# A change to a kernel

A Trainium2 kernel in raw Bass. Each change is traced through the code before it is run; then its result is given, and at the end why.

## The inputs

From the reference program:

~~~python
D_MODEL = 1024
BATCH = 1
SEQ = 1024
DEPTH = 2
N_HEADS = 8
HEAD_DIM = 64
ATT_WIDTH = N_HEADS * HEAD_DIM
POOL_GROUPS = 4
POOL_WIDTH = D_MODEL - ATT_WIDTH
POOL_GROUP_DIM = POOL_WIDTH // POOL_GROUPS
POOL_WINDOWS = (2, 4, 8, 16)
MIX_WIDTH = ATT_WIDTH + POOL_WIDTH
IN_WIDTH = 3 * ATT_WIDTH + POOL_WIDTH
DILATED_BRANCHES = ((128, 1), (512, 4), (2048, 16))
ROT_DIM = HEAD_DIM // 4
ROPE_THETA = 500000.0
N_EXPERT_GROUPS = 4
EXPERTS_PER_GROUP = 4
N_EXPERTS = N_EXPERT_GROUPS * EXPERTS_PER_GROUP
TOP_K_IN_GROUP = 2
D_EXPERT = D_MODEL // 4
RMS_EPS = 1e-6
NEG_INF = -1e30
kernel_name = "hybrid_dilated_attn_pool_hiermoe"
_drawn_inputs = setup_inputs
def setup_inputs(seed: int = 0) -> dict:
    key = jax.random.key(seed)
    ks = jax.random.split(key, 16)
    f32 = jnp.float32
    nrm = lambda k, shape: jax.random.normal(k, shape, dtype=f32)
    return {
        "x": nrm(ks[0], (BATCH, SEQ, D_MODEL)),
        "norm1_gain": 1.0 + 0.02 * nrm(ks[1], (DEPTH, D_MODEL)),
        "w_in": nrm(ks[2], (DEPTH, D_MODEL, IN_WIDTH)) * D_MODEL ** -0.5,
        "q_norm_gain": 1.0 + 0.02 * nrm(ks[3], (DEPTH, HEAD_DIM)),
        "k_norm_gain": 1.0 + 0.02 * nrm(ks[4], (DEPTH, HEAD_DIM)),
        "w_pool": nrm(ks[5], (DEPTH, POOL_GROUPS, POOL_GROUP_DIM, POOL_GROUP_DIM)) * POOL_GROUP_DIM ** -0.5,
        "pool_scale": 1.0 + 0.02 * nrm(ks[6], (DEPTH, POOL_WIDTH)),
        "w_out": nrm(ks[7], (DEPTH, MIX_WIDTH, D_MODEL)) * MIX_WIDTH ** -0.5,
        "norm2_gain": 1.0 + 0.02 * nrm(ks[8], (DEPTH, D_MODEL)),
        "w_group": nrm(ks[9], (DEPTH, D_MODEL, N_EXPERT_GROUPS)) * D_MODEL ** -0.5,
        "b_group": 0.01 * nrm(ks[10], (DEPTH, N_EXPERT_GROUPS)),
        "w_router": nrm(ks[11], (DEPTH, D_MODEL, N_EXPERTS)) * D_MODEL ** -0.5,
        "b_router": 0.01 * nrm(ks[12], (DEPTH, N_EXPERTS)),
        "w_gate": nrm(ks[13], (DEPTH, N_EXPERTS, D_MODEL, D_EXPERT)) * D_MODEL ** -0.5,
        "w_up": nrm(ks[14], (DEPTH, N_EXPERTS, D_MODEL, D_EXPERT)) * D_MODEL ** -0.5,
        "w_down": nrm(ks[15], (DEPTH, N_EXPERTS, D_EXPERT, D_MODEL)) * D_EXPERT ** -0.5,
    }
def setup_inputs(seed=0):
    import zlib
    import numpy as np
    out = dict(_drawn_inputs(seed))
    spreads = {}
    factors = {'q_norm_gain': 6.743, 'k_norm_gain': 8.0, 'b_group': 2.873, 'b_router': 4.261}
    for name, (base, spread) in spreads.items():
        noise = np.random.default_rng([zlib.crc32(name.encode()), seed]).standard_normal(out[name].shape)
        drawn = base * np.exp(spread * noise) if base else spread * noise
        out[name] = __import__('jax').numpy.asarray(drawn.astype(out[name].dtype))
    for name, factor in factors.items():
        out[name] = (out[name] * factor).astype(out[name].dtype)
    return out
~~~

## The kernel

This version passes the check below. Parts that the changes do not touch are left out, as marked.

~~~python
import math
from contextlib import ExitStack
import numpy as np
import concourse.bass as bass
from concourse import mybir
P = 128
DEPTH, SEQ, D = 2, 1024, 1024
HEADS, HD = 8, 64
ATT = HEADS * HD
NG, GD = 4, 128
POOL_WINDOWS = (2, 4, 8, 16)
BRANCHES = ((128, 1), (512, 4), (2048, 16))
ROT, THETA = HD // 4, 500000.0
EG, EPG = 4, 4
NE, FE = EG * EPG, 256
EPS = 1e-6
NEG = -1e30
T = SEQ // P
K = D // P
PAIRS = HEADS // 2
BLOCKS = (2 * SEQ - NE) // P + NE
ROWS = BLOCKS * P
NR = EG + NE
C_MASK, C_ID, C_LOW, C_ONE = 0, SEQ, SEQ + P, SEQ + 2 * P
# ... lines 25 to 35 left out
G1, G2, PSC = 0, K, 2 * K
ROWS_A = HEADS * T
GQK = 2 * K + NG
BIAS_R = GQK + 2 * HD
NPAR = BIAS_R + NR
# ... lines 41 to 43 left out
OUT_ROWS = SEQ + ROWS
BIAS = BLOCKS
def shape_constants():
    c = np.zeros((P, C_ALL), np.float32)
    row = np.arange(P)[:, None]
    dist = (T - 1) * P + row - np.arange(SEQ)[None, :]
# ... lines 50 to 52 left out
    c[:, C_MASK:C_MASK + SEQ] = np.where(count > 0, np.log(np.maximum(count, 1)), NEG)
# ... lines 54 to 57 left out
    ang = np.arange(SEQ, dtype=np.float32)[:, None] * inv_freq.astype(np.float32)[None, :]
# ... lines 59 to 69 left out
    c[:, C_SPARE:C_SPARE + 32] = SEQ + 1 + P * np.minimum(np.arange(32), BLOCKS - 1)[None, :] + row
# ... lines 71 to 73 left out
def trunk(nc, x, norm1_gain, w_in, q_norm_gain, k_norm_gain, w_pool, pool_scale, w_out,
# ... lines 75 to 80 left out
    with ctx:
# ... lines 82 to 86 left out
        token_rows = nc.dram_tensor("token_rows", (SEQ, D), f32, kind="Internal").ap()
        xr_start = -(-nc.sbuf_base // 32) * 32
        xr = sb("x_res", [P, T, D])
        PAD = 16
        AT_V = 4 * K * 512
        AT_U = AT_V + T * ATT
        AT_K = AT_U + NG * (PAD + SEQ)
        AT_Q = AT_K + 4 * SEQ
        big_start = -(-nc.sbuf_base // 32) * 32
        big = sb("big", [P, AT_Q + 4 * SEQ])
# ... lines 97 to 100 left out
        uT = big[:, AT_U:AT_K].rearrange("p (g s) -> p g s", g=NG)
        kT_r = big[:, AT_K:AT_Q]
        qT_r = big[:, AT_Q:AT_Q + 4 * SEQ]
# ... lines 104 to 109 left out
        par = sb("par", [P, NPAR])
        wr_all = sb("wr_all", [P, DEPTH * K * NR + P])
        wpool = sb("wpool", [P, NG, GD])
        st = sb("st", [P, 160])
        gate_w = sb("gate_w", [P, 2, T])
        row_tok = sb("row_tok", [P, 32], i32)
        block_e = sb("block_e", [P, 32], i32)
        start_i = sb("start_i", [P, NE + 1], i32)
# ... lines 118 to 124 stand in the diff
        list_bits = A[:, 7744:7840].bitcast(i32).rearrange("p (k b) -> p k b", k=3)
        list_gate = A[:, 7840:7872]
        row_dst = A[:, 7872:7904].bitcast(i32)
        raw_in = [u_flat.rearrange("p (k n) -> p k n", k=K), W[:, 3, :, :], kT_r.rearrange("p (k n) -> p k n", k=K),
                  u_flat.rearrange("p (k n) -> p k n", k=K)]
        w_in_hi = [part(f"w_in_hi{i}", 2 * i * K * 512, K * 512) for i in range(2)]
# ... lines 131 to 139 left out
        assert AT_E + SLOTS * E_ALL <= AT_Q + 4 * SEQ
# ... lines 141 to 153 left out
        u_nat = A[:, 7168:7680].rearrange("p (g c) -> p g c", g=NG)
        H1 = 3 * SEQ
        AT_H1 = 4 * K * 512 - H1
        q_parts = [part("q_parts0", AT_A, SEQ), part("q_parts1", AT_H1, SEQ)]
        k_high = [part("k_high0", AT_A + 4096, SEQ), part("k_high1", AT_H1 + SEQ, SEQ)]
        k_low = [part("k_low0", AT_A + 5120, SEQ), part("k_low1", AT_H1 + 2 * SEQ, SEQ)]
        att = kT_r.rearrange("p (a t c) -> p a t c", a=PAIRS, c=P)
        prT = ring(2048, SEQ, inner=P)
        pr = [A[:, at:at + SEQ] for at in (1024, 6144, 7168)]
        xs2 = ring(2048, D)
        h2T = ring(4096, D, inner=P)
        in_row = [A[:, 6144:6656].bitcast(f16).rearrange("p (t r) -> p t r", r=P),
                  wpool[:, :, :].rearrange("p g c -> p (g c)").bitcast(f16).rearrange("p (t r) -> p t r", r=P)]
# ... lines 167 to 205 left out
        pooled = sem("pooled")
# ... lines 207 to 210 left out
        s_done = sem("s_done")
# ... lines 212 to 221 left out
        pm_done = sem("pm_done")
        poolT_ready = sem("poolT_ready")
# ... lines 224 to 257 left out
        gu_split = sem("gu_split")
# ... lines 259 to 264 left out
        dn_done = sem("dn_done")
# ... lines 266 to 269 left out
        s_passed = sem("s_passed")
        def upto(l, per_layer, n):
            return l * per_layer + n + BIAS
# ... lines 273 to 280 left out
        s_wpool = sem("s_wpool")
# ... lines 282 to 313 left out
        def block_steps(eng, used, body, maybe, skip):
# ... lines 315 to 319 left out
            def group(t, m, n):
                with eng.If(used > t):
# ... lines 322 to 342 left out
        SURE = (2 * SEQ // P - 1) // RING
        SPARE = BLOCKS - 2 * SEQ // P
# ... lines 345 to 357 left out
        for name, n in (("lg", T * NR), ("M", T * NE), ("Ms", T * NE), ("OH", 2 * T * NE), ("rank", NR), ("goh", EG),
                        ("rel", 2 * T), ("rb", 2 * T), ("row", 4), ("pick", 4 * NE), ("ge", T * EG), ("ee", T * EG),
                        ("gm", T), ("gs", T), ("pt", T), ("dm", T), ("e2", T), ("rd", T), ("m12", 2 * T),
                        ("te", NE), ("start", NE), ("blk", 2 * T)):
# ... lines 362 to 369 left out
        def R(name, inner=None):
            return places[name].rearrange("p (a b) -> p a b", b=inner) if inner else places[name]
        ROW_PARAMS = ((norm1_gain, G1, K), (norm2_gain, G2, K), (pool_scale, PSC, NG))
        block = ctx.enter_context(nc.Block())
        @block.sync
        def _(sp):
# ... lines 376 to 380 left out
            def load_in(l, i, c):
                win = w_in[ds(l, 1), :, :].rearrange("a (k p) n -> p (a k) n", p=P)
                for g in range(2):
                    k = slice(g * K // 2, (g + 1) * K // 2)
                    sp.dma_start(raw_in[i][:, k, :], win[:, k, c * 512:(c + 1) * 512]).then_inc(s_win[i][g], 16)
# ... lines 386 to 388 left out
            load_in(0, 1, 2)
            sp.dma_start(cst[:, C_ID + P:C_ALL], consts[:, C_ID + P:C_ALL]).then_inc(s_cst, 16)
            for l in range(DEPTH):
                for src, at, n in ((q_norm_gain, GQK, HD), (k_norm_gain, GQK + HD, HD), (b_group, BIAS_R, EG),
                                   (b_router, BIAS_R + EG, NE)):
                    sp.dma_start(par_all[:, l, at:at + n], src[l, :].partition_broadcast(P)).then_inc(s_par, 16)
            sp.wait_ge(s_ms, 2)
            with sp.Fori(0, DEPTH) as l:
# ... lines 397 to 410 stand in the diff
                    for i in range(RING):
                        sp.wait_ge(s_xg[i], l * (16 * USES[i]))
                        sp.sem_inc(s_passed, 1)
                    for t in range(2, 2 + RING):
                        sp.dma_start(xr[:, t, :], out[t * P:(t + 1) * P, :]).then_inc(s_again[t], 16)
                    for t in range(2, 2 + RING):
# ... lines 417 to 419 left out
                    sp.sem_inc(s_passed, 1)
# ... lines 421 to 425 left out
                sp.wait_ge(pm_done, upto(l, 2 * NG, 0))
                sp.sem_inc(s_passed, 1)
                sp.wait_ge(gates_listed, upto(l, 1, 0))
                sp.sem_inc(s_passed, 1)
                sp.dma_start(wpool[:, :, :], w_pool[ds(l, 1), :, :, :].rearrange("a g c e -> c (a g) e"))\
                    .then_inc(s_wpool, 16)
                sp.wait_ge(rows_t, 1)
                sp.wait_ge(x_ready, upto(l, T, T))
                load_in(l, 2, 1)
                sp.wait_ge(win_split, upto(l, 8, 2))
                load_in(l, 3, 3)
# ... lines 437 to 449 left out
                    sp.dma_start(w_dn[slot],
                                 w_down.rearrange("l e (k p) f -> p (l e) k f", p=P)[:, ds(l * NE + e, 1), :, :]
                                 .rearrange("p a k f -> p (a k) f")).then_inc(s_dn[slot], 16)
                def report_gu(e):
                    sp.wait_ge(s_gu[slot_of(e)], l * (32 * (NE // SLOTS)) + 32 * (e // SLOTS + 1))
                    sp.sem_inc(gu_loaded, 1)
# ... lines 456 to 462 stand in the diff
                    load_gu(e)
                    load_dn(e)
                report_gu(0)
                report_dn(0)
                sp.wait_ge(op_done, upto(l, T, T))
                for e in range(2, SLOTS):
# ... lines 469 to 474 left out
                sp.sem_inc(s_passed, 1)
                for e in range(SLOTS, NE + 2):
                    if e < NE:
                        ended = sp.value_load(start_i[0:1, e - SLOTS + 1:e - SLOTS + 2], min_val=0, max_val=BLOCKS)
                        sp.wait_ge(gu_split, upto(l, 2 * BLOCKS, 2 * ended))
                        sp.sem_inc(s_passed, 1)
# ... lines 481 to 484 left out
                    if d >= SLOTS:
                        ended = sp.value_load(start_i[0:1, d - SLOTS + 1:d - SLOTS + 2], min_val=0, max_val=BLOCKS)
                        sp.wait_ge(dn_done, upto(l, BLOCKS, ended))
                        sp.sem_inc(s_passed, 1)
# ... lines 489 to 492 left out
                with sp.If(l < DEPTH - 1):
                    ended = sp.value_load(start_i[0:1, NE - 3:NE - 2], min_val=0, max_val=BLOCKS)
                    sp.wait_ge(dn_done, upto(l, BLOCKS, ended))
                    load_in((l + 1) % DEPTH, 0, 0)
        @block.gpsimd
        def _(pool):
# ... lines 499 to 502 left out
            for s in (x_ready, pooled, wo_split):
# ... lines 504 to 521 left out
            with pool.Fori(0, DEPTH) as l:
                ch.restart()
                pool.wait_ge(t_evac, upto(l, 3 * T, 3 * T))
                sA = W[:, 2, :, :].rearrange("p k n -> p (k n)")[:, 0:PAD + SEQ]
                sB = W[:, 2, :, :].rearrange("p k n -> p (k n)")[:, 1280:1280 + PAD + SEQ]
                pool.wait_ge(z_done, upto(l, 4 * T, 4 * T))
                pool.sem_inc(s_passed, 1)
                nc.gpsimd.memset(sA[:, 0:PAD], 0.0)
                nc.gpsimd.memset(uT[:, :, 0:PAD], 0.0)
                ch.link(nc.gpsimd.memset(sB[:, 0:PAD], 0.0))
                def pool_group(g):
                    win = POOL_WINDOWS[g]
                    u = uT[:, g, :]
                    src, step, bufs = u, 1, [sA, sB]
                    while step < win:
                        dst = bufs[0]
                        bufs.reverse()
                        ch.link(nc.gpsimd.tensor_tensor(out=dst[:, PAD:], in0=src[:, PAD:],
                                                        in1=src[:, PAD - step:PAD + SEQ - step], op=ALU.add))
# ... lines 541 to 543 left out
                    ch.link(nc.gpsimd.tensor_tensor(out=src[:, PAD:PAD + n], in0=src[:, PAD:PAD + n],
                                                    in1=cst[:, C_INV:C_INV + n], op=ALU.mult))
                    ch.link(nc.gpsimd.tensor_scalar(src[:, PAD + n:], src[:, PAD + n:], 1.0 / win, None, ALU.mult))
                    ins = nc.gpsimd.tensor_tensor(out=u[:, PAD:], in0=src[:, PAD:], in1=u[:, PAD:],
                                                  op=ALU.subtract)
                    ins.then_inc(pooled, 1)
                    pool.wait_ge(pooled, upto(l, NG, g + 1))
                    pool.sem_inc(s_passed, 1)
                for g in range(NG):
# ... lines 553 to 561 left out
                for h in range(2):
                    pool.wait_ge(s_wout[h], (l + 1) * 16)
                    pool.sem_inc(s_passed, 1)
                split_out(0, 0, K * 512).then_inc(wo_split, 1)
                split_out(1, 0, K * 512 - H1)
                pool.wait_ge(s_done, upto(l, 16 * PAIRS, 16 * PAIRS))
                pool.sem_inc(s_passed, 1)
                split_out(1, K * 512 - H1, K * 512).then_inc(wo_split, 1)
                pool.wait_ge(rows_known, upto(l, 1, 1))
                for i in range(2):
                    pool.wait_ge(s_tok[i], (l + 1) * (16 * (T // 2)) + 1)
                    pool.sem_inc(s_passed, 1)
                def load_rows(j, slot, m):
                    if not first(j):
                        pool.wait_ge(xtm_done, upto(l, BLOCKS, j - RING + 1))
                        pool.wait_ge(s_xg[slot], l * (16 * USES[slot]) + 16 * m)
                        pool.sem_inc(s_passed, 1)
                    pool.indirect_dma_start(
                        out=xg[slot], out_offset=None, in_=token_rows,
                        in_offset=bass.IndirectOffsetOnAxis(ap=row_tok[:, j:j + 1], axis=0),
                        bounds_check=SEQ - 1, oob_is_err=False).then_inc(s_xg[slot], 16)
                def add_rows(j):
                    pool.wait_ge(may_add, j + 1)
                    pool.wait_ge(y0_ready, upto(l, BLOCKS, j + 1))
                    pool.sem_inc(s_passed, 1)
                    pool.wait_ge(y1_ready, upto(l, BLOCKS, j + 1))
                    pool.sem_inc(s_passed, 1)
# ... lines 589 to 592 left out
                pool.sem_inc(s_passed, 1)
# ... lines 594 to 600 left out
                pool.sem_inc(s_passed, 1)
# ... lines 602 to 604 left out
        def _(a_):
# ... lines 606 to 630 left out
            def first_gain(l):
                sc.activation(par[:, G1:G1 + K], par_flat[:, ds(l * NPAR + G1, K)], ACT.Copy).then_inc(gain_in, 1)
# ... lines 633 to 642 left out
            with a_.Fori(0, DEPTH) as l:
                ch.restart()
                a_.wait_ge(x_ready, upto(l, T, 1))
                sc.activation(par[:, K:NPAR], par_flat[:, ds(l * NPAR + K, NPAR - K)], ACT.Copy).then_inc(params, 1)
                def evac_turned(h, t, n):
                    at = tile_of(h * T + t) * P
                    dst, bank = ((qT[:, :, at:at + P], 6), (kT[:, :, at:at + P], 6),
                                 (uT[:, :, PAD + at:PAD + at + P], 7))[n]
# ... lines 651 to 654 left out
                def q_top(p, a):
                    own, other = heads(a)
                    sc.activation(q_parts[a][own, :], qT[own, p, :], ACT.Copy).then_inc(q_high_in, 1)
                def k_top(p, a, c=slice(0, SEQ)):
                    own, other = heads(a)
                    sc.activation(k_high[a][own, c], kT[own, p, c], ACT.Copy).then_inc(k_high_in, 1)
                def k_other(p, a):
                    own, other = heads(a)
                    sc.activation(k_high[a][other, :], kT[own, p, :], ACT.Copy).then_inc(k_copied, 1)
                def in_act(t, par_, h):
# ... lines 665 to 684 left out
                    if h and last(t, T):
                        a_.wait_ge(t_evac, upto(l, 3 * T, 3 * T - 2))
                        k_top(0, 0, slice(P, SEQ))
# ... lines 688 to 705 left out
                def exp(m):
                    i, b = m % T, m % 2
                    nk = (i + 1) * P
                    a_.wait_ge(sm_ready, upto(l, ROWS_A, m + 1))
# ... lines 710 to 712 left out
                def att_evac(p):
                    for h in range(2):
                        a_.wait_ge(at_done, upto(l, 2 * PAIRS, p * 2 + h + 1))
                        sc.activation(attT[:, p, h * 512:(h + 1) * 512], ps[:, 4 + h, :], ACT.Copy).then_inc(at_ev, 1)
                exp(0)
                for m in range(ROWS_A):
# ... lines 719 to 722 left out
                    a_.wait_ge(pt0_done, upto(l, ROWS_A, m + 1))
                    if m >= 2:
                        a_.wait_ge(pv_done, upto(l, ROWS_A, m - 1))
# ... lines 726 to 729 left out
                    if n == 0:
                        a_.wait_ge(s_done, upto(l, ROWS_A, p * 16))
# ... lines 732 to 736 left out
                    if p < PAIRS - 1:
                        if n == 10:
                            k_other(p + 1, 0)
                        if n == 8:
                            a_.wait_ge(s_done, upto(l, ROWS_A, p * 16 + 8))
# ... lines 742 to 750 left out
                def cat_high(t, par_):
# ... lines 752 to 754 left out
                    sc.activation(cat_hi[par_][:, 4:8, :], poolT[:, :, ds(t * P, P)], ACT.Copy).then_inc(cat_top, 1)
                a_.wait_ge(at_ev, upto(l, 2 * PAIRS, 2 * PAIRS))
                a_.wait_ge(pv_done, upto(l, 16 * PAIRS, 16 * PAIRS))
                a_.wait_ge(poolT_ready, upto(l, 2 * NG, 2 * NG))
# ... lines 759 to 779 left out
                def moe_down(t, slot, m):
                    a_.wait_ge(dn_done, upto(l, BLOCKS, t + 1))
                    if not first(t):
                        a_.wait_ge(s_add, upto_added(l, t))
                        a_.sem_inc(s_passed, 1)
# ... lines 785 to 807 left out
                def maybe_down(t, slot, m):
                    with a_.If(used > t):
                        a_.wait_ge(silu_done, upto(l, BLOCKS, t + 1))
                        a_.wait_ge(aT_ready, upto(l, BLOCKS, t + 1))
                        if not last(t, BLOCKS):
                            a_.wait_ge(gu_split, upto(l, 2 * BLOCKS, 2 * t + (4 if near_end(t, BLOCKS) else 5)))
# ... lines 814 to 816 left out
                        a_.sem_inc(s_passed, 1)
# ... lines 818 to 822 left out
                def maybe_act(t, slot, m):
                    with a_.If(used > t):
# ... lines 825 to 840 left out
                a_.sem_inc(s_passed, 1)
                used = a_.value_load(start_i[0:1, NE:NE + 1], min_val=2 * SEQ // P, max_val=BLOCKS)
                e1 = expert_of(1)
                for i in range(2):
                    a_.wait_ge(s_tok[i], (l + 1) * (16 * (T // 2)) + 1)
                    a_.sem_inc(s_passed, 1)
                a_.wait_ge(s_base, (l + 1) * (16 * T))
                a_.sem_inc(s_passed, 1)
# ... lines 849 to 859 left out
                block_steps(a_, used, moe_act, maybe_act, skip_act)
# ... lines 861 to 872 left out
        def _(dve):
            ve = nc.vector
            ch = Chain(dve, s_dve)
            for s in (staged, win_split, r_ready, hT_ready, var_ready, zqk_free, qk_ready, sm_ready, pt1_ev, o_ev,
                      poolT_ready, cat_ready, x_upd, xs2_ready, h2T_ready, logits, ge_ready, dm_ready, chosen, placed, located, rows_known, routed,
                      xgT_ready, a_ready, y0_ready, gate_parts, gu_split):
                dve.sem_inc(s, BIAS)
            ch.link(ve.memset(wr_all[:, DEPTH * K * NR:], 0.0))
            def rsqrt(ss, sd, r, tmp, scale):
                ch.link(ve.tensor_scalar(tmp, ss, scale, EPS, ALU.mult, ALU.add))
                ch.link(ve.reciprocal(r, sd))
                ch.link(ve.tensor_tensor(out=tmp, in0=tmp, in1=r, op=ALU.mult))
                ch.link(ve.tensor_tensor(out=tmp, in0=tmp, in1=r, op=ALU.mult))
                ch.link(ve.tensor_scalar(tmp, tmp, -0.5, 1.5, ALU.mult, ALU.add))
                ch.link(ve.tensor_tensor(out=r, in0=tmp, in1=r, op=ALU.mult))
            def times_gain(dst, gain, banks, waited):
                for h in range(2):
                    ins = ve.tensor_tensor(out=dst[:, 4 * h:4 * h + 4, :],
                                           in0=ps[:, banks + h, :].rearrange("p (a c) -> p a c", c=P),
                                           in1=spread(gain[:, 4 * h:4 * h + 4], P), op=ALU.mult)
# ... lines 893 to 897 left out
            def gain1(l, n):
                dve.wait_ge(xt_done, upto(l, TURNS, turns_to(n)))
                hi, lo = hT_hi[tile_of(n) % 2], hT_lo[tile_of(n) % 2]
                for h in range(2):
                    ins = ve.tensor_tensor(out=hi[:, 4 * h:4 * h + 4, :],
                                           in0=ps[:, h, :].rearrange("p (a c) -> p a c", c=P),
                                           in1=spread(par[:, G1 + 4 * h:G1 + 4 * h + 4], P), op=ALU.mult)
                ch.link(ins)
                for k in range(K):
                    ins = ve.scalar_tensor_tensor(out=lo[:, k, :], in0=ps[:, k // 4, (k % 4) * P:(k % 4 + 1) * P],
                                                  scalar=par[:, G1 + k:G1 + k + 1], in1=hi[:, k, :].bitcast(f32),
                                                  op0=ALU.mult, op1=ALU.subtract)
# ... lines 910 to 917 left out
            def first_q_low(l):
                dve.wait_ge(q_high_in, upto(l, 2 * PAIRS, 1))
                ve.tensor_tensor(out=q_parts[0][HD:P, :], in0=qT[0:HD, 0, :],
# ... lines 921 to 936 left out
            def norm_qk(l, t, par_, h):
# ... lines 938 to 940 left out
                ch.link(ve.tensor_scalar(st[:, 16:24], st[:, 16:24], 1.0 / HD, EPS, ALU.mult, ALU.add))
# ... lines 942 to 946 left out
                ch.link(ve.tensor_tensor(out=tmp, in0=var, in1=r, op=ALU.mult))
                ch.link(ve.tensor_tensor(out=tmp, in0=tmp, in1=r, op=ALU.mult))
                ch.link(ve.tensor_scalar(tmp, tmp, -0.5 * scale, 1.5 * scale, ALU.mult, ALU.add))
                ch.link(ve.scalar_tensor_tensor(out=r, in0=tmp, scalar=st[:, 128 + tile_of(n):129 + tile_of(n)], in1=r,
                                                op0=ALU.mult, op1=ALU.mult))
# ... lines 952 to 956 left out
                ve.tensor_tensor(out=z, in0=ps[:, 2 + 2 * par_, :].rearrange("p (h c) -> p h c", c=HD),
                                 in1=spread(r, HD), op=ALU.mult).then_inc(zqk_free, 1)
                dve.wait_ge(zqk_free, upto(l, 2 * T, n + 1))
                g = par[:, GQK + HD * h:GQK + HD * (h + 1)].unsqueeze(1).to_broadcast([P, HEADS, HD])
                ch.link(ve.tensor_tensor(out=z, in0=z, in1=g, op=ALU.mult))
# ... lines 962 to 964 left out
                ve.tensor_tensor(out=rope[:, 0, :, :], in0=z[:, :, 0:ROT], in1=table(C_COS, 0, ROT), op=ALU.mult)
                ve.tensor_tensor(out=rope[:, 1, :, 0:half], in0=z[:, :, half:ROT], in1=table(C_SIN, 0, half), op=ALU.mult)
                ch.link(ve.tensor_tensor(out=rope[:, 1, :, half:ROT], in0=z[:, :, 0:half],
                                         in1=table(C_SIN, half, half), op=ALU.mult))
# ... lines 969 to 980 left out
            with dve.Fori(0, DEPTH) as l:
# ... lines 982 to 984 left out
                def k_lower(p, a, n, c=slice(0, SEQ)):
                    own = slice(HD * a, HD * (a + 1))
                    dve.wait_ge(k_high_in, upto(l, 2 * PAIRS + 1, n))
                    return ve.tensor_tensor(out=k_low[a][own, c], in0=kT[own, p, c],
                                            in1=k_high[a][own, c].bitcast(f32), op=ALU.subtract)
                def first_copy(c):
                    return ve.tensor_copy(k_high[0][HD:P, c], kT[0:HD, 0, c])
                def q_low(p, a, n):
                    own, other = slice(HD * a, HD * (a + 1)), slice(HD * (1 - a), HD * (2 - a))
                    dve.wait_ge(q_high_in, upto(l, 2 * PAIRS, n + 1))
                    ve.tensor_tensor(out=q_parts[a][other, :], in0=qT[own, p, :],
                                     in1=q_parts[a][own, :].bitcast(f32), op=ALU.subtract)
                for n, c in enumerate((slice(P, SEQ), slice(0, P))):
# ... lines 998 to 1003 left out
                def mask(m):
                    n, i, b = m % 16, m % T, m % 2
                    nk = (i + 1) * P
                    if m >= 3:
# ... lines 1008 to 1010 left out
                        else:
                            dve.wait_ge(pt0_done, upto(l, ROWS_A, j + 1))
                    dve.wait_ge(s_done, upto(l, ROWS_A, m + 1))
                    dve.sem_inc(s_passed, 1)
                    ve.tensor_tensor_reduce(
                        out=pr[m % 3][:, 0:nk], in0=ps[:, 2 * b:2 * b + 2, :].rearrange("p a c -> p (a c)")[:, 0:nk],
                        in1=cst[:, C_MASK + SEQ - nk:C_MASK + SEQ], scale=-1.0, scalar=3.0e38, op0=ALU.add,
                        op1=ALU.min, accum_out=st[:, 64 + n:65 + n]).then_inc(sm_ready, 1)
                def half_evac(m):
                    i, b = m % T, m % 2
                    dve.wait_ge(pt1_done, upto(l, 8 * PAIRS, 4 * (m // T) + i - 3))
                    if m >= 2:
                        dve.wait_ge(pv_done, upto(l, ROWS_A, m - 1))
                    ve.tensor_copy(prT[b][:, 4:i + 1, :], ps[:, 5, 0:(i - 3) * P]
                                   .rearrange("p (a c) -> p a c", c=P)).then_inc(pt1_ev, 1)
                def over_sum(hd):
                    p, a = hd // 2, hd % 2
                    den, r = st[:, 80 + T * a:80 + T * (a + 1)], st[:, 112 + T * a:112 + T * (a + 1)]
                    dve.wait_ge(p_ready, upto(l, ROWS_A, T * hd + T))
                    ch.link(ve.reciprocal(r, den))
                    dve.wait_ge(pv_done, upto(l, ROWS_A, T * hd + T))
# ... lines 1032 to 1037 stand in the diff
                for m in range(ROWS_A):
                    p, n = m // 16, m % 16
                    if m + 2 < ROWS_A:
                        mask(m + 2)
                    if m % T >= 4:
# ... lines 1043 to 1048 stand in the diff
                            q_low(q, a, 2 * q + a)
# ... lines 1050 to 1060 stand in the diff
                    if 0 < t < T - 1:
                        dve.wait_ge(ranked, upto(l, T, t))
                    ve.scalar_tensor_tensor(out=R("lg", NR)[:, ds(t, 1), :],
                                            in0=ps[:, 6 + par_, 0:NR].unsqueeze(1),
                                            scalar=st[:, 8 + par_:9 + par_] if last(t, T) else 1.0,
                                            in1=par[:, BIAS_R:BIAS_R + NR].unsqueeze(1), op0=ALU.mult,
                                            op1=ALU.add).then_inc(logits, 1)
                def gain2(t, par_):
                    dve.wait_ge(xt2_done, upto(l, T, t + 1))
                    if last(t, T):
                        times_gain(h2T[par_], par[:, G2:G2 + K], 4, h2T_ready)
                    else:
                        ve.tensor_copy(h2T[par_], ps[:, 4:6, :].rearrange("p a (k n) -> p (a k) n", n=P)).then_inc(h2T_ready, 1)
                def cat_low(t, par_):
                    dve.wait_ge(cat_top, upto(l, T, t + 1))
                    for c, src in ((0, attT), (4, poolT)):
# ... lines 1077 to 1087 left out
                def choose(t):
# ... lines 1089 to 1095 left out
                    tt(R("beats", 32), R("beats", 32),
                       cst[:, C_BEATS:C_BEATS + 32].unsqueeze(1).to_broadcast([P, NR // 4, 32]), ALU.mult)
# ... lines 1098 to 1101 left out
                    ve.scalar_tensor_tensor(out=R("M", NE)[:, t, :].rearrange("p (g e) -> p g e", e=EPG), in0=places,
                                            scalar=2.0, in1=group, op0=ALU.is_lt, op1=ALU.mult).then_inc(chosen, 1)
                    for k in range(2):
                        ins = ve.scalar_tensor_tensor(out=OH[:, t, k, :].rearrange("p (g e) -> p g e", e=EPG), in0=places,
                                                      scalar=float(k), in1=group, op0=ALU.is_equal, op1=ALU.mult)
# ... lines 1107 to 1114 left out
                def place(a, b):
# ... lines 1116 to 1119 left out
                    tt(pick, OH[:, a:b, :, :], ranks.unsqueeze(2).to_broadcast([P, n, 2, NE]), ALU.mult)
# ... lines 1121 to 1127 left out
                    ch.link(ve.scalar_tensor_tensor(out=row, in0=rb[:, a:b, :], scalar=-float(P), in1=rel[:, a:b, :],
                                                    op0=ALU.mult, op1=ALU.add))
# ... lines 1130 to 1134 left out
                def out_dve(t, par_, m):
# ... lines 1136 to 1155 left out
                    ve.scalar_tensor_tensor(out=xs2[par_], in0=xr[:, t, :], scalar=r, in1=gain2_row,
                                            op0=ALU.mult, op1=ALU.mult).then_inc(xs2_ready, 1)
# ... lines 1158 to 1168 left out
                ch.link(ve.tensor_reduce(R("te"), big, AX.X, ALU.add))
                big = R("tmp")[:, 0:NE * NE].rearrange("p (e f) -> p e f", f=NE)
                tt(big, R("te").unsqueeze(1).to_broadcast([P, NE, NE]),
                   cst[:, C_LT:C_LT + NE * NE].rearrange("p (e f) -> p e f", f=NE), ALU.mult)
# ... lines 1173 to 1175 left out
                tt(big, OH, R("start").unsqueeze(1).unsqueeze(1).to_broadcast([P, T, 2, NE]), ALU.mult)
# ... lines 1177 to 1180 left out
                ve.tensor_tensor(out=in_block, in0=R("tmp2", 32), in1=spread(cst[:, C_TOK:C_TOK + 2 * T], 32),
                                 op=ALU.mult).then_inc(located, 1)
# ... lines 1183 to 1187 left out
                ch.link(ve.tensor_scalar(R("spare"), ps[:, 2, 0:32], 0.0, float(2 * SEQ), ALU.is_equal, ALU.mult))
# ... lines 1189 to 1191 left out
                ch.link(ve.tensor_tensor(out=start_i[:, NE:NE + 1], in0=R("start")[:, NE - 1:NE],
                                         in1=R("te")[:, NE - 1:NE], op=ALU.add))
# ... lines 1194 to 1200 left out
                dve.sem_inc(s_passed, 1)
                picked = R("picked").rearrange("p (t k e) -> p t k e", k=2, e=NE)
                tt(picked, OH, el.unsqueeze(2).to_broadcast([P, T, 2, NE]), ALU.mult)
# ... lines 1204 to 1207 left out
                tt(R("spare"), R("spare"), cst[:, C_SPARE:C_SPARE + 32], ALU.mult)
                ch.link(ve.scalar_tensor_tensor(out=row_dst[:, :], in0=ps[:, 2, 0:32], scalar=-1.0, in1=R("spare"),
                                                op0=ALU.add, op1=ALU.add))
                def gu_low(raw, t, slot, h):
                    dve.wait_ge(gu_top, upto(l, 2 * BLOCKS, 2 * t + h + 1))
                    i = (2 * slot + h) % 3
                    ve.tensor_tensor(out=gu_lo[i], in0=raw, in1=gu_hi[i].bitcast(f32), op=ALU.subtract)\
                        .then_inc(gu_split, 1)
# ... lines 1216 to 1229 left out
                tt(gate_w[:, 0, :], R("rd"), R("pt"), ALU.mult)
                tt(gate_w[:, 1, :], gate_w[:, 0, :], R("e2"), ALU.mult)
                rows_evac(0)
                dve.wait_ge(s_base, (l + 1) * (16 * T))
                dve.sem_inc(s_passed, 1)
# ... lines 1235 to 1241 left out
                for k in range(3):
                    ins = ve.tensor_tensor(out=in_gate[:, :, k, :], in0=R("tmp3", 32), in1=spread(parts[:, k, :], 32),
                                           op=ALU.mult)
                ins.then_inc(gate_parts, 1)
                used = dve.value_load(start_i[0:1, NE:NE + 1], min_val=2 * SEQ // P, max_val=BLOCKS)
                def y_evac(t, slot, m):
                    dve.wait_ge(dn_done, upto(l, BLOCKS, t + 1))
# ... lines 1249 to 1258 left out
                def moe_dve(t, slot, m):
# ... lines 1260 to 1268 left out
                    ve.scalar_tensor_tensor(out=act, in0=ps[:, 2, FE:2 * FE], scalar=list_gate[:, ds(t, 1)], in1=sg,
                                            op0=ALU.mult, op1=ALU.mult).then_inc(a_ready, 1)
# ... lines 1271 to 1278 left out
                def maybe_evac(t, slot, m):
                    with dve.If(used > t):
# ... lines 1281 to 1285 left out
                        dve.sem_inc(s_passed, 1)
                    with dve.Else():
                        dve.sem_inc(y0_ready, 1)
                def maybe_dve(t, slot, m):
                    with dve.If(used > t):
                        moe_dve(t, slot, m)
                    with dve.Else():
                        maybe_evac(t - 1, *before(slot, m))
                        if not last(t, BLOCKS):
                            dve.sem_inc(xgT_ready, 1)
                            dve.sem_inc(gu_split, 1 if near_end(t, BLOCKS) else 2)
                        dve.sem_inc(a_ready, 1)
                def skip_dve(t, m, n):
                    maybe_evac(t - 1, 0, m)
                    dve.sem_inc(xgT_ready, rows_ahead(t, n))
                    dve.sem_inc(gu_split, halves_ahead(t, n))
                    dve.sem_inc(a_ready, n)
                    dve.sem_inc(y0_ready, n - 1)
                block_steps(dve, used, moe_dve, maybe_dve, skip_dve)
# ... lines 1305 to 1318 left out
        def _(pe):
            te = nc.tensor
            for s in (xt_done, z_done, tqk_done, s_done, pt0_done, pt1_done, pv_done, at_done, pm_done,
                      op_done, xt2_done, rt_done, ranked, counted, listed, gates_listed, xtm_done, gu_done, gu_half, a_t_done, dn_done):
# ... lines 1323 to 1325 left out
            te.transpose(ps[:, 7, 0:DEPTH * GQK], par_rows, ident[0:DEPTH * GQK, 0:DEPTH * GQK]).then_inc(rows_t, 1)
            def transposes(bank, srcs):
                for i, src in enumerate(srcs):
                    ins = te.transpose(ps[:, bank + i // 4, (i % 4) * P:(i % 4 + 1) * P], src, ident)
# ... lines 1330 to 1332 left out
            with pe.Fori(0, DEPTH) as l:
# ... lines 1334 to 1337 left out
                def z(par_, i, split, turned):
                    hi = w_in_hi[i].rearrange("p (k n) -> p k n", k=K)
                    lo = w_in_lo[i].rearrange("p (k n) -> p k n", k=K)
                    for k in range(K):
                        if split is not None and k % (K // 2) == 0:
                            pe.wait_ge(win_split, upto(l, 8, 2 * split + k // (K // 2) + 1))
                        for n, (a, b) in enumerate(((hT_hi, hi), (hT_hi, lo), (hT_lo, hi))):
                            ins = te.matmul(ps[:, 2 + 2 * par_ + i, :], a[turned][:, k, :], b[:, k, :],
# ... lines 1346 to 1352 left out
                def turn_u(t):
                    pe.wait_ge(u_copied, upto(l, T, t + 1))
                    transposes(7, [u_nat[:, g, :] for g in range(NG)]).then_inc(tqk_done, 1)
# ... lines 1356 to 1387 left out
                pe.sem_inc(s_passed, 1)
                def scores(m):
# ... lines 1390 to 1394 left out
                    if m >= 2:
                        pe.wait_ge(sm_ready, upto(l, ROWS_A, m - 1))
                    nk = (i + 1) * P
                    for c in range(0, nk, 512):
                        w = min(512, -(-(nk - c) // 256) * 256)
                        te.matmul(ps[:, 2 * b + c // 512, 0:w], q_parts[a][:, i * P:(i + 1) * P],
                                  k_high[a][:, c:c + w], start=True, stop=False)
                        ins = te.matmul(ps[:, 2 * b + c // 512, 0:w], q_parts[a][:, i * P:(i + 1) * P],
                                        k_low[a][:, c:c + w], start=False, stop=True)
                    ins.then_inc(s_done, 1)
                def probs_t(m):
                    i, b = m % T, m % 2
                    pe.wait_ge(p_ready, upto(l, ROWS_A, m + 1))
                    pe.wait_ge(pt0_ev, upto(l, ROWS_A, m))
# ... lines 1409 to 1413 left out
                def probs_v(m):
                    hd, i, b = m // T, m % T, m % 2
                    pe.wait_ge(pt0_ev, upto(l, ROWS_A, m + 1))
# ... lines 1417 to 1420 left out
                    for j in range(i + 1):
                        ins = te.matmul(ps[:, 6 + hd % 2, i * HD:(i + 1) * HD], prT[b][:, j, :],
                                        v[:, j, hd * HD:(hd + 1) * HD], start=j == 0, stop=j == i)
                    ins.then_inc(pv_done, 1)
                def att_t(p):
                    pe.wait_ge(o_ev, upto(l, HEADS, 2 * p + 2))
                    pe.wait_ge(pt0_ev, upto(l, ROWS_A, min(16 * p + 20, ROWS_A)))
# ... lines 1428 to 1437 stand in the diff
                    probs_t(m)
                    if m >= 16 and m % 16 == 3:
# ... lines 1440 to 1455 stand in the diff
                    hi = w_o_hi[h].rearrange("p (k n) -> p k n", k=K)
                    lo = w_o_lo[h].rearrange("p (k n) -> p k n", k=K)
                    for k in ks:
                        for n, (a, b) in enumerate(((cat_hi, hi), (cat_hi, lo), (cat_lo, hi))):
                            ins = te.matmul(ps[:, 2 * par_ + h, :], a[par_][:, k, :], b[:, k, :],
                                            start=k == 0 and n == 0, stop=k == K - 1 and n == 2)
                    return ins
                def rank(t):
                    pe.wait_ge(chosen, upto(l, T, t + 1))
                    out_ = ps[:, rank_bank(t), P + t * NE:P + (t + 1) * NE]
                    ins = te.matmul(out_, low, R("M", NE)[:, t, :], start=True, stop=t == 0)
                    if t:
                        ins = te.matmul(out_, ones, R("Ms", NE)[:, t, :], start=False, stop=True)
# ... lines 1469 to 1477 left out
                def router(t, par_):
                    pe.wait_ge(h2T_ready, upto(l, T, t + 1))
                    for k in range(K):
                        ins = te.matmul(ps[:, 6 + par_, 0:P], h2T[par_][:, k, :],
# ... lines 1482 to 1520 left out
                te.matmul(ps[:, 1, 0:NE], ones, R("Ms", NE)[:, T - 1, :], start=True, stop=False)
                te.matmul(ps[:, 1, 0:NE], ones, R("M", NE)[:, T - 1, :], start=False, stop=True).then_inc(counted, 1)
                rank(T - 1)
                pe.wait_ge(located, upto(l, 1, 1))
                for c in range(2 * T):
                    ins = te.matmul(ps[:, 2, 0:32], in_row[c // T][:, c % T, :], in_block[:, c, :],
# ... lines 1527 to 1539 left out
                def gate_up(t, slot):
                    for k in range(K):
                        h = k // (K // 2)
                        if k % (K // 2) == 0:
                            pe.wait_ge(gu_split, upto(l, 2 * BLOCKS, 2 * t + h + 1))
                        c = slice(k % (K // 2) * 2 * FE, (k % (K // 2) + 1) * 2 * FE)
                        hi, lo = gu_hi[(2 * slot + h) % 3][:, c], gu_lo[(2 * slot + h) % 3][:, c]
                        for n, (a, b) in enumerate(((xgT_hi, hi), (xgT_hi, lo), (xgT_lo, hi))):
                            ins = te.matmul(ps[:, 2, :], a[:, k, :], b, start=k == 0 and n == 0,
# ... lines 1549 to 1552 left out
                def down(t):
# ... lines 1554 to 1557 left out
                    pe.sem_inc(s_passed, 1)
                    at = weights(t)
                    for h in range(2):
                        for k in range(2):
                            ins = te.matmul(ps[:, 4 + h, :], aT[:, k, :], big[:, ds(at + (E_GU + k * D + 512 * h), 512)],
                                            start=k == 0, stop=k == 1)
                    ins.then_inc(dn_done, 1)
                xtm(0, 0, 0)
                used = pe.value_load(start_i[0:1, NE:NE + 1], min_val=2 * SEQ // P, max_val=BLOCKS)
                def list_gates():
                    pe.wait_ge(gate_parts, upto(l, 1, 1))
                    for c in range(2 * T):
                        ins = te.matmul(ps[:, 7, 0:96], in_row[c // T][:, c % T, :],
# ... lines 1571 to 1573 left out
                def moe_pe(t, slot, m):
# ... lines 1575 to 1577 left out
                    pe.sem_inc(s_passed, 1)
# ... lines 1579 to 1587 left out
                def maybe_down(t):
                    with pe.If(used > t):
# ... lines 1590 to 1592 left out
                        pe.wait_ge(dn_done, upto(l, BLOCKS, t + 1))
                        pe.sem_inc(s_passed, 1)
                    with pe.Else():
                        pe.sem_inc(dn_done, 1)
                def maybe_pe(t, slot, m):
                    with pe.If(used > t):
# ... lines 1599 to 1607 left out
                def skip_pe(t, m, n):
# ... lines 1609 to 1614 left out
                    pe.sem_inc(dn_done, n - 1)
                block_steps(pe, used, moe_pe, maybe_pe, skip_pe)
# ... lines 1617 to 1619 left out
def kernel(**inputs):
# ... lines 1621 to 1630 left out
    return r.results[0]["out_x"][:SEQ].reshape(1, SEQ, D)
~~~

## The check

Each version is built for the chip and then run in the instruction-level simulator with its race detector on. The run must end, and the outputs must be finite and agree with the reference within bounds. A version can fail by a data race, a semaphore race, a deadlock, NaN or inf, wrong values, a read of memory that it has not written, or a refusal by the build. The simulator fills memory that was never written with NaN and refuses most reads of bytes that still belong to an earlier tile.

## Change 1, to the kernel above

~~~diff
--- before.py
+++ after.py
@@ -118,7 +118,7 @@
         ps = ctx.enter_context(nc.psum_tensor("ps", [P, 8, 512], f32))
         qT = qT_r[:, :].rearrange("p (a s) -> p a s", a=PAIRS)
         kT = kT_r[:, :].rearrange("p (a s) -> p a s", a=PAIRS)
-        attT, poolT = qT, kT
+        attT, poolT = qT, uT[:, :, PAD:PAD + SEQ]
         v = v_r[:, :].rearrange("p (t c) -> p t c", t=T)
         u_flat = big[:, AT_U:AT_U + K * 512]
         gate_bits = A[:, 7680:7680 + 6 * T].bitcast(i32).rearrange("p (k c) -> p k c", k=3)
@@ -397,14 +397,14 @@
                 wout = w_out[ds(l, 1), :, :].rearrange("a (k p) n -> p (a k) n", p=P)
                 with sp.If(l > 0):
                     used = sp.value_load(start_i[0:1, NE:NE + 1], min_val=2 * SEQ // P, max_val=BLOCKS)
+                    sp.wait_ge(dn_done, upto(l, BLOCKS, used - BLOCKS))
+                    sp.sem_inc(s_passed, 1)
+                    load_in(l, 1, 2)
                     sp.wait_ge(s_add, upto_added(0, used))
                     sp.sem_inc(s_passed, 1)
                     for t in range(2):
                         sp.dma_start(xr[:, t, :], out[t * P:(t + 1) * P, :]).then_inc(s_again[t], 16)
                     sp.sem_inc(spare_may, 1)
-                    sp.wait_ge(dn_done, upto(l, BLOCKS, used - BLOCKS))
-                    sp.wait_ge(gu_split, upto(l, 2 * BLOCKS, 0))
-                    load_in(l, 1, 2)
                     for t in range(2):
                         sp.wait_ge(s_again[t], l * 16)
                         sp.sem_inc(x_ready, 1)
@@ -456,7 +456,7 @@
                 def report_dn(e):
                     sp.wait_ge(s_dn[slot_of(e)], l * (16 * (NE // SLOTS)) + 16 * (e // SLOTS + 1))
                     sp.sem_inc(dn_loaded, 1)
-                sp.wait_ge(pm_done, upto(l, 2 * NG, 2 * NG))
+                sp.wait_ge(s_done, upto(l, ROWS_A, ROWS_A))
                 sp.dma_start(gain2_row, norm2_gain[ds(l, 1), :].to_broadcast([P, D])).then_inc(s_gain2, 16)
                 sp.wait_ge(cat_ready, upto(l, T, T))
                 for e in range(2):
@@ -1032,6 +1032,11 @@
                     ve.tensor_tensor(out=att[:, p, :, HD * a:HD * (a + 1)],
                                      in0=ps[:, 6 + a, :].rearrange("p (t c) -> p t c", c=HD),
                                      in1=spread(r, HD), op=ALU.mult).then_inc(o_ev, 1)
+                def mixed(n):
+                    g, h = n // 2, n % 2
+                    dve.wait_ge(pm_done, upto(l, 2 * NG, n + 1))
+                    ve.tensor_scalar(poolT[:, g, 512 * h:512 * h + 512], ps[:, 2 * h + 1, :],
+                                     par[:, PSC + g:PSC + g + 1], None, ALU.mult).then_inc(poolT_ready, 1)
                 ch.restart()
                 mask(0)
                 mask(1)
@@ -1043,6 +1048,8 @@
                         half_evac(m)
                     if m >= T and m % T == 1:
                         over_sum(m // T - 1)
+                    if 3 <= m // T < 7 and m % T < 2:
+                        mixed(2 * (m // T - 3) + m % T)
                     a, q = 1 - n // T, p + n // T
                     if q < PAIRS:
                         if n % T == 1:
@@ -1050,11 +1057,6 @@
                         if n % T == 2:
                             k_lower(q, a, 2 * q + a + 2).then_inc(staged, 1)
                 over_sum(HEADS - 1)
-                for n in range(2 * NG):
-                    g, h = n // 2, n % 2
-                    dve.wait_ge(pm_done, upto(l, 2 * NG, n + 1))
-                    ve.tensor_scalar(poolT[:, g, 512 * h:512 * h + 512], ps[:, n % 4, :],
-                                         par[:, PSC + g:PSC + g + 1], None, ALU.mult).then_inc(poolT_ready, 1)
                 ch.restart()
                 def add_bias(t, par_):
                     dve.wait_ge(rt_done, upto(l, T, t + 1))
@@ -1428,10 +1430,19 @@
                     pe.wait_ge(pt1_ev, upto(l, 8 * PAIRS, 8 * p + 8))
                     for h in range(2):
                         transposes(4 + h, [att[:, p, 4 * h + i, :] for i in range(4)]).then_inc(at_done, 1)
+                def mix(n):
+                    g, h = n // 2, n % 2
+                    if n == 0:
+                        pe.wait_ge(s_wpool, (l + 1) * 16)
+                        pe.wait_ge(pooled, upto(l, NG, NG))
+                    te.matmul(ps[:, 2 * h + 1, :], wpool[:, g, :], uT[:, g, PAD + 512 * h:PAD + 512 * h + 512],
+                              start=True, stop=True).then_inc(pm_done, 1)
                 scores(0)
                 scores(1)
                 for m in range(ROWS_A):
                     if m + 2 < ROWS_A:
+                        if 3 <= (m + 2) // T < 7 and (m + 2) % T in (4, 5):
+                            pe.wait_ge(poolT_ready, upto(l, 2 * NG, 2 * ((m + 2) // T - 3) + m % T - 1))
                         scores(m + 2)
                     if m >= 20 and m % 16 == 4:
                         pe.wait_ge(at_ev, upto(l, 2 * PAIRS, m // 16 * 2))
@@ -1440,16 +1451,10 @@
                         att_t(m // 16 - 1)
                     if m >= 1:
                         probs_v(m - 1)
+                    if 3 <= m // T < 7 and m % T < 2:
+                        mix(2 * (m // T - 3) + m % T)
                 probs_v(ROWS_A - 1)
                 att_t(PAIRS - 1)
-                pe.wait_ge(s_wpool, (l + 1) * 16)
-                pe.wait_ge(pooled, upto(l, NG, NG))
-                for n in range(2 * NG):
-                    g, h = n // 2, n % 2
-                    if n >= 4:
-                        pe.wait_ge(poolT_ready, upto(l, 2 * NG, n - 3))
-                    te.matmul(ps[:, n % 4, :], wpool[:, g, :], uT[:, g, PAD + 512 * h:PAD + 512 * h + 512],
-                                  start=True, stop=True).then_inc(pm_done, 1)
                 pe.wait_ge(poolT_ready, upto(l, 2 * NG, 2 * NG))
                 pe.wait_ge(at_ev, upto(l, 2 * PAIRS, 2 * PAIRS))
                 def project(par_, h, ks=range(K)):
~~~

### Trace

1. The diff, hunk by hunk.
 a. `poolT` moves from `kT` to `uT[:, :, PAD:PAD + SEQ]`, inside `big`.
 b. Sync, `l > 0`: `load_in(l, 1, 2)` (writes `W[:, 3]`) moves ahead of the `s_add` wait. The `dn_done` wait moves with it, and the `gu_split` wait at `upto(l, 2 * BLOCKS, 0)` is deleted.
 c. Sync: the `gain2_row` load waits for `s_done` ROWS_A, not `pm_done` 2*NG.
 d. Vector: `mixed(n)` is added, reading bank `2 * h + 1`.
 e. Vector: it is called at heads 3..6, rows 0 and 1 of each.
 f. Vector: the old loop over banks `n % 4` goes.
 g. Tensor: `mix(n)` is added, and `scores(m + 2)` gains a `poolT_ready` wait.
 h. Tensor: calls to `mix` enter the row loop, and the old block with its `s_wpool` and `pooled` waits goes. Both waits reappear at `n == 0`.

2. Hunk a: does the in-place write damage a later `mix`? `mix(n)` reads `uT[:, g, PAD + 512h : PAD + 512h + 512]`. `mixed(n)` writes exactly those columns after `pm_done` n+1. No other n reads that (g, h) pair, since n = 2g + h runs 0..7 once. The pooling result is complete first: `pooled` NG is waited at n = 0, and later matmuls follow on the same queue. No damage.

3. Who overwrites `uT` before the concatenation reads it? Experts 0 and 1 load after `cat_ready` T. `cat_low` waits `cat_top` t+1, which the scalar copy of `poolT` raises. Scalar waits `poolT_ready` 2*NG before the concatenation. Both readers are therefore covered. Moving `poolT` off `kT` also removes its overlap with `att`, which `att_t` still reads.

4. Are the PSUM banks free for `mix`? Row m = 24 (head 3, i = 0) has b = 0, and `scores(24)` writes only bank 0 because nk = 128. Bank 1 last held `scores(22)` (i = 6). `scores(24)` waited `sm_ready` m-1 = 23, meaning masks 0..22 are done. Row 25 takes bank 3, last held by `scores(23)`; `scores(25)` waited 24 masks. At the last pair, rows 48 and 49, the same sums give 47 and 48. All free.

5. Is the bank read out before `scores` returns to it? Bank 1 is next written by `scores(28)` (i = 4), issued at m = 26. The new wait value is 2*(28//8 - 3) + 26%8 - 1 = 1, so n = 0 is out. `scores(29)` at m = 27 waits for 2. For head 6, m = 50 gives 2*3 + 1 = 7 and m = 51 gives 8. Rows i = 2 and 3 use only banks 0 and 2. The counts match.

6. Can the interleaving deadlock? At Vector m = 24, `mask(26)` needs `scores(26)`, which Tensor issues at m = 24 before `mix(0)`. `mixed(0)` needs `mix(0)`, which follows `probs_t(24)` and `probs_v(23)`. Those need rows whose masks and half evacuations precede `mixed(0)` on Vector. At m = 25, `over_sum(2)` needs `pv_done` of row 23, issued in Tensor's iteration 24. Staging for the next head follows `mixed`, but its scores come only at row 6 of the head. `wpool` is loaded early on Sync. No cycle appears.

7. `mixed` operands: one PSUM tensor, an SBUF [P, 1] scalar and an SBUF output are legal on Vector. The fp32 matmul output is 512 columns, one bank.

8. Later waits that relied on the late `pm_done`: scalar waits `at_ev` 2*PAIRS and `pv_done`, and Tensor waits `at_ev` before projecting. The last scores are consumed by then. These hold without it.

9. Hunk c: which bytes does `gain2_row` own? Its definition is left out. `s_done` ROWS_A frees `q_parts`, `k_high` and `k_low`, but not `pr`, `v` or `prT`. If it sits in one of the former the wait suffices; the printed lines do not settle it.

10. Hunk b: what occupies `W[:, 3]` (floats 12288..16383 of `big`) late in the previous layer? `s_gu` counts use `NE // SLOTS` per layer and experts beyond the first two wait `op_done`, which fits SLOTS = 4. One expert needs 4096 gate/up floats plus 2048 down floats, so four need 24576. The assertion ends them by AT_Q + 4*SEQ = 32832, so AT_E is at most 8256. The four slots therefore cover floats 8256 to 24575 whatever AT_E is, and `W[:, 3]` lies wholly inside expert storage.

11. Does `dn_done` cover its readers? The target is (l-1)*BLOCKS + used + BIAS: the last used block's down matmuls are done. Tensor is in order, so direct weight reads are covered. Raw gate/up weights, however, are also read by scalar (`gu_hi`) and Vector: `gu_low` does `in0=raw` and then increments `gu_split`.

12. Do those splits stop at the last used block? `maybe_down` on scalar, inside `used > t`, waits `gu_split` at 2t + 5. Block t needs only 2t + 2, so three halves are split ahead. In `maybe_dve` the used branch runs `moe_dve(t)` with no printed test on t+1, while an unused block adds only 2. With used = 24, t = 23 splits up to half 50, covering block 24 and the first half of block 25, neither used. They read raw weights of whichever expert `block_e` names there; the lines that compute it are left out.

13. Is half 2t+4 ordered before `dn_done` t+1? It goes to buffer (2t+4) % 3 = (2t+1) % 3, which `gate_up(t)` reads, so it cannot start before that block's gate/up finishes. The down path needs `a_ready` and the transposed activations, and no printed line makes that path wait for split-ahead halves. `maybe_down` on scalar waits for `aT_ready` and then separately for `gu_split`, so one is not taken to imply the other. The body of `moe_dve` after `a_ready` is left out.

14. Did anything else hold the load back? Formerly, `s_add` came first (its adds need `y1_ready`, behind that scalar wait), followed by an explicit `gu_split` total of l*2*BLOCKS. Both are now absent ahead of `load_in`. The DMA may write `W[:, 3]` while Vector or scalar still reads raw weights there. The Trainium skill's DMA page puts a DMA's semaphore waiting on the issuing sequencer, so only Sync's printed wait holds the transfer back.

15. Weighing: the pooling interleave is consistent in banks, counts and order. The `gain2_row` wait is plausible but unseen. The weakest place is the early `load_in(l, 1, 2)`, whose remaining wait does not cover the speculative splits that the deleted wait covered. The forecast is a data race at the start of the second layer, tempered by the unseen layout and `moe_dve` order.

Verdict before the run: it fails with a data race (chance of passing: 42 in 100).

### Result

The version failed with a data race.

~~~text
RaceCondition: Single-core race (core 0)
WRITE(big) without proper synchronization with prior op READ(big) which is DVE instruction #981, but this WRITE is only synchronized with DVE instructions through #980. The current op is SDMA packets on HWDGE queue of SP (qSPDynamicHW) engines 0,1,2,3,4,5,6,7,8,9,10,11,12,13,14,15 (#75 on engine 0).
Prior Instruction I-6605 : DVE TensorTensor out=[dt.float32r@gu_lo1_77_set:[[2048, 128], [1, 2048]]] in=[dt.float32@big_set:R[DVE_tmp_6616][[32832, 128], [1, 2048]], dt.float32@gu_hi1_74_set:[[2048, 128], [1, 2048]]] op=AluOpType.subtract  update:S[gu_split]++1
Current Instruction I-139 :  SP DMACopy out=[dt.float32@big_set+14336:[[32832, 128], [512, 4], [1, 512]], R64[SP_bcreg0_lo:SP_bcreg0_hi]] in=[dt.float32@in_w_in_set:R[SP_tmp_137][[2048, 128], [262144, 4], [1, 512]], R64[SP_bcreg0_lo:SP_bcreg0_hi]] queue=qSPDynamicHW mode=Copy oob_is_err=True cce_op=AluOpType.bypass single_packet=False ant_dge_precooked=True  update:S[s_win11]+=16
~~~

## Trying a fix

Steps 12 to 14 found it. DVE #981, `gu_low`'s subtract of `gu_hi1` into `gu_lo1`, still reads `big` as the SP DMA writes offset 14336, `W[:, 3]`'s second half (`s_win11`); SP knows DVE through #980. The deleted `gu_split` wait must precede the moved `load_in(l, 1, 2)`.

~~~diff
--- before.py
+++ after.py
@@ -400,4 +400,5 @@
                     sp.wait_ge(dn_done, upto(l, BLOCKS, used - BLOCKS))
                     sp.sem_inc(s_passed, 1)
+                    sp.wait_ge(gu_split, upto(l, 2 * BLOCKS, 0))
                     load_in(l, 1, 2)
                     sp.wait_ge(s_add, upto_added(0, used))
~~~

The total `l * 2 * BLOCKS + BIAS` includes every split of the previous layer, and each `gu_low` follows `gu_top`, so scalar's raw reads are covered too. The load still precedes the `s_add` wait. The new order could deadlock if a late split needed `spare_may`, but the printed Vector skip path shows no such need. Second-layer conflicts in left-out lines, formerly covered by `s_add`, are the remaining risk; passing is likely. Chance of passing: 88 in 100.

The patched version passed the check.

The pass confirms that the restored `gu_split` wait cures the fault, in the simulator only; the patched version was not run on a chip. The moved load and the `s_add` wait behind it now also wait for all split counts, so their overlap with the trailing splits is given up; the load stays ahead of `s_add`. That scalar's raw reads come before `gu_top` rests on left-out lines. What waits for `spare_may` is left out too, so the argument against a deadlock was incomplete; the pass shows none in the simulated run. No run tested the other hunks alone.

## Why change 1 failed

A down matmul's completion covers only the reads that are ordered before it. Scalar's `maybe_down` waits for `gu_split` at 2t + 5 (2t + 4 where `near_end` holds), while `gate_up(t)` needs 2t + 2, so a trailing split feeds no matmul that `dn_done` covers. Before the change, the explicit `gu_split` total stood directly ahead of the load.

On a chip the overlap is possible too: engines synchronize only through semaphores, so the DMA may overwrite weights under the read. Tensor waits for every half of a used block before its down matmuls, so the late half belongs to an unused block; no run here shows whether a result would change.

The trace in hindsight. The forecast was right, with the right cause. Steps 11 to 14 decided it.

Steps 10, 12 and 13 rested partly on left-out lines: the value of SLOTS, the computation of `block_e`, and the body of `moe_dve`. The message settles the doubt in 13: a trailing split is indeed unordered against the load.

The pass of the patched version, which keeps the early `gain2_row` load and the pooling interleave, closes step 9's doubt for the simulator only.

To carry over. When a load is moved earlier or one of its waits is deleted, list every engine and DMA that reads or writes the overwritten bytes, including reads done ahead for later blocks, and check that a remaining wait covers each one, directly or through a chain of waits; completion of one block's matmul does not by itself cover an operand split done ahead for a later block.
